# A change to a kernel

A Trainium2 kernel in Tile. Each change is traced through the code before it is run; then its result is given, and at the end why.

## The reference

~~~python
import math
import jax, jax.numpy as jnp
from jax import lax
import numpy as np
D_MODEL = 1024
BATCH = 1
SEQ = 512
DEPTH = 1
PLE_DIM = 256
HEAD_DIM = 64
A_Q_HEADS = 8
A_KV_HEADS = 2
A_GROUP = A_Q_HEADS // A_KV_HEADS
A_WINDOW = 128
B_HEADS = 8
B_PATTERNS = ((128, 1), (512, 4), (2048, 16))
N_HEADS_TOTAL = A_Q_HEADS + B_HEADS
A_Q = A_Q_HEADS * HEAD_DIM
A_KV = A_KV_HEADS * HEAD_DIM
B_W = B_HEADS * HEAD_DIM
D_IN = A_Q + 2 * A_KV + 3 * B_W
D_MIX = A_Q + B_W
D_FF = 2816
NUM_BUCKETS = 32
MAX_DISTANCE = 2048
BLOCK = 128
EPS = 1e-6
NEG_INF = -1e30
kernel_name = "hymba_swa_sink_dilated_macaron_layer"
def rms_norm(x, g):
    xf = x.astype(jnp.float32)
    y = xf * lax.rsqrt(jnp.mean(xf * xf, axis=-1, keepdims=True) + EPS)
    return (y * g.astype(jnp.float32)).astype(x.dtype)
def swiglu(x, w_gu, w_down):
    g, u = jnp.split(x @ w_gu, 2, axis=-1)
    return (jax.nn.silu(g) * u) @ w_down
def t5_bucket(dist):
    max_exact = NUM_BUCKETS // 2
    n = jnp.maximum(dist, 0)
    nf = jnp.maximum(n, 1).astype(jnp.float32)
    large = max_exact + (jnp.log(nf / max_exact) / math.log(MAX_DISTANCE / max_exact)
                         * (NUM_BUCKETS - max_exact)).astype(jnp.int32)
    large = jnp.minimum(large, NUM_BUCKETS - 1)
    return jnp.where(n < max_exact, n, large)
def banded_attention(q, k, v, rel_bias, max_dist, stride):
    n, L, hkv, grp, dh = q.shape
    bq = math.gcd(L, BLOCK)
    nb = L // bq
    nk = bq + max_dist
    pad = ((0, 0), (max_dist, 0), (0, 0), (0, 0))
    k_pad = jnp.pad(k, pad)
    v_pad = jnp.pad(v, pad)
    key_idx = jnp.arange(nb)[:, None] * bq + jnp.arange(nk)[None, :]
    kb = k_pad[:, key_idx]
    vb = v_pad[:, key_idx]
    qb = q.reshape(n, nb, bq, hkv, grp, dh)
    logits = jnp.einsum('nbqhgd,nbkhd->nbhgqk', qb, kb,
                        preferred_element_type=jnp.float32) * (dh ** -0.5)
    rel = jnp.arange(bq)[:, None] + max_dist - jnp.arange(nk)[None, :]
    bias = rel_bias[t5_bucket(rel * stride)].astype(jnp.float32)
    bias = bias.reshape(bq, nk, hkv, grp).transpose(2, 3, 0, 1)
    in_band = (rel >= 0) & (rel <= max_dist)
    key_pos = key_idx - max_dist
    valid = in_band[None] & (key_pos >= 0)[:, None, :]
    logits = jnp.where(valid[None, :, None, None], logits + bias, NEG_INF)
    m = jnp.max(logits, axis=-1)
    pr = jnp.exp(logits - m[..., None])
    s = jnp.sum(pr, axis=-1)
    o = jnp.einsum('nbhgqk,nbkhd->nbqhgd', pr, vb.astype(jnp.float32))
    o = o.reshape(n, L, hkv, grp, dh)
    m = m.transpose(0, 1, 4, 2, 3).reshape(n, L, hkv, grp)
    s = s.transpose(0, 1, 4, 2, 3).reshape(n, L, hkv, grp)
    return o, m, s
def to_classes(t, r):
    b, s = t.shape[:2]
    rest = t.shape[2:]
    t = jnp.moveaxis(t.reshape((b, s // r, r) + rest), 2, 1)
    return t.reshape((b * r, s // r) + rest)
def from_classes(t, b, r):
    n, L = t.shape[:2]
    rest = t.shape[2:]
    t = jnp.moveaxis(t.reshape((b, r, L) + rest), 1, 2)
    return t.reshape((b, L * r) + rest)
def sink_swa_gqa(q_a, k_a, v_a, sinks, rel_bias_a):
    b, s, _ = q_a.shape
    q = q_a.reshape(b, s, A_KV_HEADS, A_GROUP, HEAD_DIM)
    k = k_a.reshape(b, s, A_KV_HEADS, HEAD_DIM)
    v = v_a.reshape(b, s, A_KV_HEADS, HEAD_DIM)
    o, m, den = banded_attention(q, k, v, rel_bias_a, A_WINDOW - 1, 1)
    sink = sinks.reshape(A_KV_HEADS, A_GROUP).astype(jnp.float32)
    m_all = jnp.maximum(m, sink)
    scale = jnp.exp(m - m_all)
    total = den * scale + jnp.exp(sink - m_all)
    o = o * (scale / total)[..., None]
    return o.reshape(b, s, A_Q)
def dilated_mixture(q_b, k_b, v_b, rel_bias_b):
    b, s, _ = q_b.shape
    q = q_b.reshape(b, s, B_HEADS, 1, HEAD_DIM)
    k = k_b.reshape(b, s, B_HEADS, HEAD_DIM)
    v = v_b.reshape(b, s, B_HEADS, HEAD_DIM)
    outs, maxes, dens = [], [], []
    for window, dil in B_PATTERNS:
        o, m, den = banded_attention(to_classes(q, dil), to_classes(k, dil), to_classes(v, dil),
                                     rel_bias_b, window // dil, dil)
        outs.append(from_classes(o, b, dil))
        maxes.append(from_classes(m, b, dil))
        dens.append(from_classes(den, b, dil))
    m_stack = jnp.stack(maxes)
    m_all = jnp.max(m_stack, axis=0)
    w = jnp.exp(m_stack - m_all)
    num = jnp.sum(w[..., None] * jnp.stack(outs), axis=0)
    den_all = jnp.sum(w * jnp.stack(dens), axis=0)
    return (num / den_all[..., None]).reshape(b, s, B_W)
def setup_inputs(seed: int = 0) -> dict:
    key = jax.random.key(seed)
    ks = jax.random.split(key, 24)
    f32 = jnp.float32
    def w(k, shape, fan_in):
        return jax.random.normal(k, shape, f32) * (fan_in ** -0.5)
    def gain(k, shape):
        return 1.0 + 0.05 * jax.random.normal(k, shape, f32)
    def small(k, shape, scale=0.02):
        return scale * jax.random.normal(k, shape, f32)
    D = D_MODEL
    return {
        "x": jax.random.normal(ks[0], (BATCH, SEQ, D), f32),
        "p": jax.random.normal(ks[1], (DEPTH, BATCH, SEQ, PLE_DIM), f32),
        "rel_bias": small(ks[2], (NUM_BUCKETS, N_HEADS_TOTAL), 0.5),
        "ffn1_pre_g": gain(ks[3], (DEPTH, D)),
        "ffn1_w_gu": w(ks[4], (DEPTH, D, 2 * D_FF), D),
        "ffn1_w_down": w(ks[5], (DEPTH, D_FF, D), D_FF),
        "ffn1_post_g": gain(ks[6], (DEPTH, D)),
        "attn_pre_g": gain(ks[7], (DEPTH, D)),
        "w_in": w(ks[8], (DEPTH, D, D_IN), D),
        "b_in": small(ks[9], (DEPTH, D_IN)),
        "sinks": small(ks[10], (DEPTH, A_Q_HEADS), 0.5),
        "w_out": w(ks[11], (DEPTH, D_MIX, D), D_MIX),
        "b_out": small(ks[12], (DEPTH, D)),
        "attn_post_g": gain(ks[13], (DEPTH, D)),
        "ffn2_pre_g": gain(ks[14], (DEPTH, D)),
        "ffn2_w_gu": w(ks[15], (DEPTH, D, 2 * D_FF), D),
        "ffn2_w_down": w(ks[16], (DEPTH, D_FF, D), D_FF),
        "ffn2_post_g": gain(ks[17], (DEPTH, D)),
        "ple_pre_g": gain(ks[18], (DEPTH, D)),
        "w_ple_gate": w(ks[19], (DEPTH, D, D), D),
        "w_ple_proj": w(ks[20], (DEPTH, PLE_DIM, D), PLE_DIM),
        "ple_post_g": gain(ks[21], (DEPTH, D)),
    }
def reference(x, p, rel_bias, ffn1_pre_g, ffn1_w_gu, ffn1_w_down, ffn1_post_g,
              attn_pre_g, w_in, b_in, sinks, w_out, b_out, attn_post_g,
              ffn2_pre_g, ffn2_w_gu, ffn2_w_down, ffn2_post_g,
              ple_pre_g, w_ple_gate, w_ple_proj, ple_post_g):
    h = x
    splits = [A_Q, A_Q + A_KV, A_Q + 2 * A_KV, A_Q + 2 * A_KV + B_W, A_Q + 2 * A_KV + 2 * B_W]
    for i in range(DEPTH):
        f = swiglu(rms_norm(h, ffn1_pre_g[i]), ffn1_w_gu[i], ffn1_w_down[i])
        h = h + 0.5 * rms_norm(f, ffn1_post_g[i])
        z = rms_norm(h, attn_pre_g[i]) @ w_in[i] + b_in[i]
        q_a, k_a, v_a, q_b, k_b, v_b = jnp.split(z, splits, axis=-1)
        out_a = sink_swa_gqa(q_a, k_a, v_a, sinks[i], rel_bias[:, :A_Q_HEADS])
        out_b = dilated_mixture(q_b, k_b, v_b, rel_bias[:, A_Q_HEADS:])
        mix = jnp.concatenate([out_a, out_b], axis=-1).astype(x.dtype)
        att = mix @ w_out[i] + b_out[i]
        h = h + rms_norm(att, attn_post_g[i])
        f = swiglu(rms_norm(h, ffn2_pre_g[i]), ffn2_w_gu[i], ffn2_w_down[i])
        h = h + 0.5 * rms_norm(f, ffn2_post_g[i])
        gate = jax.nn.sigmoid(rms_norm(h, ple_pre_g[i]) @ w_ple_gate[i])
        e = p[i] @ w_ple_proj[i]
        h = h + rms_norm(gate * e, ple_post_g[i])
    return h
_drawn_inputs = setup_inputs
def setup_inputs(seed=0):
    import zlib
    import numpy as np
    out = dict(_drawn_inputs(seed))
    spreads = {}
    factors = {'sinks': 8.0,
     'ffn2_pre_g': 2.912,
     'ffn2_post_g': 4.168,
     'ple_pre_g': 19.184,
     'ple_post_g': 3.035}
    for name, (base, spread) in spreads.items():
        noise = np.random.default_rng([zlib.crc32(name.encode()), seed]).standard_normal(out[name].shape)
        drawn = base * np.exp(spread * noise) if base else spread * noise
        out[name] = __import__('jax').numpy.asarray(drawn.astype(out[name].dtype))
    for name, factor in factors.items():
        out[name] = (out[name] * factor).astype(out[name].dtype)
    return out
~~~

## The kernel

This version passes the check below. Parts that the changes do not touch are left out, as marked.

~~~python
import math
from contextlib import ExitStack
import numpy as np
import concourse.bass as bass
import concourse.tile as tile
from concourse import mybir
from concourse.masks import make_identity
from concourse._compat import with_exitstack
F32 = mybir.dt.float32
F32R = mybir.dt.float32r
AF = mybir.ActivationFunctionType
ALU = mybir.AluOpType
S, D, FF, DIN = 512, 1024, 2816, 2304
P, NT, NK, NFF = 128, 4, 8, 22
EPS = 1e-6
MASKED = -8e30
# ... lines 17 to 24 left out
def bias_constants():
    b = _buckets(512)
    out = []
    for n, far in ((640, 511), (384, 255)):
        pick = np.zeros((32, n), np.float32)
        add = np.full((8, n), MASKED, np.float32)
        for r in range(n):
# ... lines 32 to 36 left out
            if c:
                pick[b[d], r] = 8.0
                add[:, r] = 8.0 * math.log(c)
        out += [pick, add]
    return out
@with_exitstack
def hybrid_layer(ctx: ExitStack, tc: tile.TileContext, x, p, rel_bias, ffn1_pre_g, ffn1_w_gu, ffn1_w_down,
# ... lines 44 to 48 left out
    psp = ctx.enter_context(tc.tile_pool(name="ps", bufs=1, space=bass.MemoryType.PSUM))
# ... lines 50 to 54 left out
    PS = psp.tile([P, 8, 512], F32, name="banks", tag="banks")
    XH = sb([P, NK, 512], F32R, "xh")
    XL = sb([P, NK, 512], F32R, "xl")
    HB = sb([P, 2, NFF, 512], F32R, "hb")
    WR = sb([P, 8, 1024], F32R, "wr")
    RAW = sb([P, 3, 1024], F32, "raw")
    FB = sb([P, 7 * 1024], F32, "fb")
    BC = sb([P, 3, 1024], F32, "bc")
    ident = sb([P, P], F32, "ident")
    bfeat = sb([P, 18], F32, "bfeat")
# ... lines 65 to 75 left out
    def mm(o, l, r, start, stop):
        nc.tensor.matmul(o, l, r, start=start, stop=stop)
    def f32(a):
        return a.bitcast(F32)
    def ht(u):
        return (HB[:, 0, 2 * u:2 * u + 2, :].rearrange("p a b -> p (a b)"),
                HB[:, 1, 2 * u:2 * u + 2, :].rearrange("p a b -> p (a b)"))
    ring = [(WR[:, 2 * i, :], WR[:, 2 * i + 1, :]) for i in range(4)]
    W = {}
    state = {"raw": 0, "lo": nc.vector}
    def source(key):
        kind, i = key[0], key[1]
        if kind in ("g1", "u1", "g2", "u2"):
            w = ffn1_w_gu if kind[1] == "1" else ffn2_w_gu
            off = (FF if kind[0] == "u" else 0) + i * P
            return dram(w, off, [[2 * FF, P], [P * 2 * FF, NK], [1, P]])
        if kind == "z":
            return dram(w_in, i * P, [[DIN, P], [P * DIN, NK], [1, P]])
        if kind == "vb":
            return dram(w_in, 2 * i * P * DIN + VB_COL, [[DIN, P], [P * DIN, 2], [1, 512]])
        w = {"d1": ffn1_w_down, "d2": ffn2_w_down, "o": w_out, "gate": w_ple_gate, "ple": w_ple_proj}[kind]
        return dram(w, i * P * D, [[D, P], [1, D]])
    def prep(key, slot):
        hi, lo = slot
        raw = RAW[:, state["raw"] % 3, :]
        state["raw"] += 1
        src = source(key)
        dst = raw
        if key[0] in ("g1", "u1", "g2", "u2", "z"):
            dst = raw.rearrange("p (k c) -> p k c", k=NK)
        elif key[0] == "vb":
            dst = raw.rearrange("p (k c) -> p k c", k=2)
        nc.sync.dma_start(dst, src)
        nc.scalar.copy(hi, raw)
        state["lo"].tensor_tensor(lo, raw, f32(hi), op=ALU.subtract)
        W[key] = slot
    todo = []
    free = list(ring)
    retired = []
    def pump():
        while todo and free:
            prep(todo.pop(0), free.pop(0))
    def release(key):
        slot = W.pop(key)
        if not any(slot is r for r in retired):
            free.append(slot)
        pump()
    def kview(slot, k):
        return slot[0][:, k * P:(k + 1) * P], slot[1][:, k * P:(k + 1) * P]
    def wstat(o, slot, k, cols, start, stop):
        wh, wl = kview(slot, k)
        mm(o, wh, XH[:, k, cols], start, False)
        mm(o, wh, XL[:, k, cols], False, False)
        mm(o, wl, XH[:, k, cols], False, stop)
    def xstat(outs, ah, al, wh, wl, start, stop):
        n = len(outs)
        for i in range(n):
            mm(outs[i], ah, wh[:, i * 512:(i + 1) * 512], start, False)
        for i in range(n):
            mm(outs[i], ah, wl[:, i * 512:(i + 1) * 512], False, False)
        for i in range(n):
            mm(outs[i], al, wh[:, i * 512:(i + 1) * 512], False, stop)
    def slot2(i):
        return PS[:, 2 * i:2 * i + 2, :]
    def flat(a):
        return a.rearrange("p a b -> p (a b)")
    cnt = {"h": 0, "x": 0, "s": 0}
    def buf(kind):
        i = cnt[kind]
        cnt[kind] += 1
        base = {"x": 0, "h": 3}[kind] + i % 3
        return FB[:, base * 1024:(base + 1) * 1024]
    def col():
        i = cnt["s"] % 32
        cnt["s"] += 1
        return small[:, i:i + 1]
    def rstd(src, junk, half):
        ms, r = col(), col()
        nc.scalar.activation(junk, src, AF.Square, scale=1.0 / (16.0 if half else 32.0), accum_out=ms)
        nc.gpsimd.tensor_scalar(ms, ms, 4 * EPS if half else EPS, None, op0=ALU.add)
        nc.gpsimd.tensor_tensor(r, ms, neghalf, op=ALU.pow)
        return r
    def load_h(t, src=None):
        h = buf("h")
# ... lines 160 to 173 stand in the diff
    def transpose_x(t, xs, slot):
# ... lines 175 to 184 stand in the diff
    def gu_half(ffn, ff, slot, cols):
        ps = slot2(slot)
        for i, kind in enumerate("gu"):
# ... lines 188 to 193 stand in the diff
        nc.scalar.activation(sg, ps[:, 0, :], AF.Silu)
        nc.vector.tensor_tensor(sg, sg, ps[:, 1, :], op=ALU.mult)
        nc.scalar.copy(HB[:, 0, ff, :], sg)
        nc.vector.tensor_tensor(HB[:, 1, ff, :], sg, f32(HB[:, 0, ff, :]), op=ALU.subtract)
    def gu_slot(ff):
        return {0: 0, 1: 2, 2: 3}.get(ff, (ff + 2) % 4)
    def down_part(ffn, t, k, slot, w):
        cols = slice(t * P, (t + 1) * P)
        ps = slot2(slot)
        xstat([ps[:, 0, :], ps[:, 1, :]], HB[:, 0, k, cols], HB[:, 1, k, cols], w[0], w[1], k == 0, k == NFF - 1)
    halfA, halfB, full = slice(0, 256), slice(256, 512), slice(0, 512)
    HEAD_FF = 3
    todo += [("ple", 0), ("ple", 1)]
# ... lines 207 to 222 stand in the diff
        for t in range(NT):
# ... lines 224 to 229 stand in the diff
    for _ in range(2):
        prep(todo.pop(0), free.pop(0))
    xts.append(load_h(2, x))
    xss[2] = pre(2, xts[2], g_pre, buf("x"))
    xts.append(load_h(3, x))
    for t in range(NT):
        ps = slot2(t)
        for k in range(2):
            c = slice(k * 512 + t * P, k * 512 + (t + 1) * P)
            w = W[("ple", k)]
            xstat([ps[:, 0, :], ps[:, 1, :]], pT[0][:, c], pT[1][:, c], w[0], w[1], k == 0, k == 1)
# ... lines 241 to 246 stand in the diff
    def ffn(n, wait_tr, after_first, extra_slots):
# ... lines 248 to 269 stand in the diff
                down_part(n, t, k, t, W[("d" + n, k)])
            release(("d" + n, k))
# ... lines 272 to 277 stand in the diff
                    release(("d" + n, k))
            finish(t)
    rb, br = FB[0:32, 4096:4112], FB[0:18, 4224:4352]
    tabs = [(640, pick_b, add_b, 8, tbb, 5120), (384, pick_a, add_a, 0, tba, 3072)]
    def tables_load():
        nc.sync.dma_start(rb, rel_bias)
        for n, pick, add, h0, dst, base in tabs:
            nc.sync.dma_start(FB[0:32, base:base + n], pick)
            nc.sync.dma_start(FB[0:8, base + 640 if n == 384 else 4352:(base + 640 if n == 384 else 4352) + n], add)
        nc.sync.dma_start(br, b_in.rearrange("(f c) -> f c", c=P))
        nc.sync.dma_start(psink, dram(sinks, 0, [[0, P], [1, 8]]))
        nc.vector.tensor_scalar(nsink, psink, -1.0, None, op0=ALU.mult)
    def tables(slot, slot_after):
        ps = slot2(slot)
        nc.tensor.transpose(PS[:, 2 * slot_after, 0:18], br, ident[:18, :18])
        nc.vector.tensor_copy(bfeat, PS[:, 2 * slot_after, 0:18])
        for n, pick, add, h0, dst, base in tabs:
            pk, ab = FB[0:32, base:base + n], (base + 640 if n == 384 else 4352)
            ad = FB[0:8, ab:ab + n]
            for c in range(0, n, 512):
                w = min(512, n - c)
                o = ps[0:8, 0, 0:w] if w == 512 else (ps[0:8, 1, 0:w] if w == 128 else ps[0:8, 1, 128:128 + w])
                mm(o, rb[:, h0:h0 + 8], pk[:, c:c + w], True, True)
# ... lines 301 to 311 stand in the diff
        nc.scalar.activation(spare, neghalf, func)
    def first_extra():
        table_of(AF.Exp)
        free.extend([ht(0), ht(1)])
        retired.extend([free[-1], free[-2]])
        pump()
# ... lines 318 to 340 stand in the diff
            w = W[("vb", k // 2)]
# ... lines 342 to 347 stand in the diff
        rv = raw.rearrange("p (h c) -> p h c", c=64)
        vt = vtile(t)
# ... lines 350 to 359 stand in the diff
    g_pre = bcast(1, ffn2_pre_g)
    MH, ML = HB[:, 0, 6:14, :], HB[:, 1, 6:14, :]
    VAT = HB[:, 0, 4:6, :].rearrange("p a (b g s c) -> p (a b) g s c", b=2, g=2, s=2)
    qslot = [ht(9)[0], ht(9)[1]]
    kslot = [ht(7), ht(8)]
    pt_b = [(ht(10)[0], ht(10)[1]), ht(5), ht(6)]
    ptb2 = [HB[:, 1, 4, :], HB[:, 1, 5, :]]
    def heads(a):
        return a.rearrange("p (h c) -> p h c", h=2)
    def tab(s):
        if s >= 4:
            return FB[:, 6144 + (s % 2) * 512:6656 + (s % 2) * 512]
        return FB[:, 6144:7168] if s % 2 == 0 else FB[:, 5120:6144]
    def pa(s, j):
        base = (s % 2) * 4096 + j * 896
        return FB[:, base:base + 896]
    def load_tab(s):
        if s < 4:
            nc.sync.dma_start(tab(s).rearrange("p (h c) -> p h c", h=2),
                              dram(tbb, 2 * s * P * 640 + 127, [[639, P], [P * 640, 2], [1, 512]]))
        else:
            nc.sync.dma_start(tab(s).rearrange("p (h c) -> p h c", h=2),
                              dram(tba, 2 * (s - 4) * P * 384 + 127, [[383, P], [P * 384, 2], [1, 256]]))
    def z_mm(f, bank, k0, k1):
        for k in range(k0, k1):
# ... lines 385 to 406 stand in the diff
        return raw
    def va_transpose(raw, bank):
        for t in range(NT):
            nc.tensor.transpose(PS[:, bank, t * P:(t + 1) * P], raw[:, t * P:(t + 1) * P], ident)
        v = PS[:, bank, :].rearrange("p (t g c) -> p t g c", t=4, g=2)
        nc.scalar.copy(VAT[:, :, :, 0, :], v)
        nc.vector.tensor_tensor(VAT[:, :, :, 1, :], v, f32(VAT[:, :, :, 0, :]), op=ALU.subtract)
    OFFB = [0, 128, 384, 768]
    stat = {}
    def stats(n):
        i = cnt.setdefault("st", 0)
        cnt["st"] += 1
        return small[:, 32 + (i % 8) * 4:32 + (i % 8) * 4 + n]
    def qk_b(s, j):
        q, kh, kl = heads(qslot[s % 2])[:, j, :], heads(kslot[s % 2][0])[:, j, :], heads(kslot[s % 2][1])[:, j, :]
        Pm = FB[:, j * 1280:(j + 1) * 1280]
        tb = tab(s)[:, j * 512:(j + 1) * 512]
        nm, rs = stats(4), stats(4)
        for i in range(NT):
            w = max(256, (i + 1) * P)
            o = (PS[:, 3, 0:256], PS[:, 3, 256:512], PS[:, 4, 0:384], PS[:, 5, :])[i]
            qi = q[:, i * P:(i + 1) * P]
            mm(o, qi, kh[:, :w], True, False)
            mm(o, qi, kl[:, :w], False, True)
        for i in range(NT):
            o = (PS[:, 3, 0:256], PS[:, 3, 256:512], PS[:, 4, 0:384], PS[:, 5, :])[i]
            n = (i + 1) * P
            pi = Pm[:, OFFB[i]:OFFB[i] + n]
            nc.vector.tensor_tensor_reduce(out=pi, in0=o[:, :n], in1=tb[:, 384 - i * P:512], scale=-0.125,
                                           scalar=3.0e38, op0=ALU.add, op1=ALU.min, accum_out=nm[:, i:i + 1])
            nc.scalar.activation(pi, pi, AF.Exp, bias=nm[:, i:i + 1], scale=-1.0, accum_out=rs[:, i:i + 1])
        nc.vector.reciprocal(rs, rs)
        for i in range(NT):
            pi = Pm[:, OFFB[i]:OFFB[i] + (i + 1) * P]
            nc.vector.tensor_scalar(pi, pi, rs[:, i:i + 1], None, op0=ALU.mult)
    def tr_b(s, j):
        Pm = FB[:, j * 1280:(j + 1) * 1280]
        def blk(i, kb):
            return Pm[:, OFFB[i] + kb * P:OFFB[i] + (kb + 1) * P]
        hi, lo = pt_b[(2 * s + j) % 3]
        for kb, bank, base in ((0, 6, 0), (1, 7, -128), (3, 7, 0), (2, 3, -256)):
# ... lines 448 to 460 stand in the diff
        h = 2 * s + j
        o = PS[:, 2, :]
        parts = [(0, hi, 0, 512, 0), (1, hi, 512, 384, 128), (2, bh, 0, 256, 256), (3, hi, 896, 128, 384)]
        n = 0
        for kb, t, c, w, oc in parts:
            v = vtile(kb)[:, h, :, :].rearrange("p s c -> p (s c)")
# ... lines 467 to 482 stand in the diff
        h = 2 * (s - 4) + j
        q, kh, kl = heads(qslot[s % 2])[:, j, :], heads(kslot[0][0])[:, g, :], heads(kslot[0][1])[:, g, :]
        Pm = pa(s, j)
        tb = tab(s)[:, j * 256:(j + 1) * 256]
        nm, rs = stats(4), stats(4)
        es = stats(4)
        def sview(i):
            return PS[:, 4 + i // 2, (i % 2) * 256:(i % 2 + 1) * 256]
        for i in range(NT):
            k0 = max(0, i - 1) * P
            qi = q[:, i * P:(i + 1) * P]
            mm(sview(i), qi, kh[:, k0:k0 + 256], True, False)
            mm(sview(i), qi, kl[:, k0:k0 + 256], False, True)
        for i in range(NT):
# ... lines 497 to 499 left out
            nc.vector.tensor_tensor_reduce(out=pi, in0=sview(i)[:, :n], in1=tb[:, 256 - n:256], scale=-0.125,
                                           scalar=nsink[:, h:h + 1], op0=ALU.add, op1=ALU.min,
                                           accum_out=nm[:, i:i + 1])
            nc.scalar.activation(pi, pi, AF.Exp, bias=nm[:, i:i + 1], scale=-1.0, accum_out=rs[:, i:i + 1])
        nc.scalar.activation(es, nm, AF.Exp, bias=psink[:, h:h + 1])
        nc.vector.tensor_tensor(rs, rs, es, op=ALU.add)
        nc.vector.reciprocal(rs, rs)
        for i in range(NT):
            n = 128 if i == 0 else 256
            c = 0 if i == 0 else i * 256 - 128
            pi = Pm[:, c:c + n]
            nc.vector.tensor_scalar(pi, pi, rs[:, i:i + 1], None, op0=ALU.mult)
    PTA = [ht(10), ht(8)]
    def tr_a(s, n):
        blks = range(0, 4) if n == 0 else range(4, 7)
        for b in blks:
            for j in range(2):
                c = (b - blks[0]) * 256 + j * P
                nc.tensor.transpose(PS[:, 6 + c // 512, c % 512:c % 512 + P], pa(s, j)[:, b * P:(b + 1) * P], ident)
# ... lines 519 to 526 stand in the diff
            o = PS[:, 2 + i // 2, (i % 2) * 256:(i % 2 + 1) * 256]
            v = VAT[:, kb, g, :, :].rearrange("p s c -> p (s c)")
            hi, lo = PTA[0] if n < 4 else PTA[1]
            c = (n % 4) * 256
# ... lines 531 to 536 stand in the diff
        for j in range(2):
            def pick(a):
                return a.rearrange("p (i h c) -> p i h c", i=4, h=2)[:, :, j, :]
            raw = FB[j * 64:(j + 1) * 64, 2560:3072].rearrange("p (i c) -> p i c", i=4)
            nc.vector.tensor_tensor(raw, pick(ov[0:64, :]), pick(tmp), op=ALU.add)
        mix_split(s)
    wslot = [0, 2, 3, 1]
    order = [(m, 4 + m) for m in range(4)] + [(m, m - 4) for m in range(4, 8)]
    def out_part(t, m):
        ps = slot2(wslot[t])
        cols = slice(t * P, (t + 1) * P)
        w = W[("o", order[m][1])]
        xstat([ps[:, 0, :], ps[:, 1, :]], MH[:, m, cols], ML[:, m, cols], w[0], w[1], m == 0, m == 7)
    def q_at(s, f):
        return lambda b: q_evac(s, f, b)
# ... lines 552 to 568 stand in the diff
            if m % 2:
                yield
    fills = filling()
    def fill():
# ... lines 573 to 579 stand in the diff
    for n, (s, j) in enumerate(heads_b):
        qk_b(s, j)
        if j == 1 and s < 2:
            load_tab(s + 2)
        if n >= 2:
            pv_b(*heads_b[n - 2], pts.pop(n - 2))
        fill()
        if n >= 1:
            pts[n - 1] = tr_b(*heads_b[n - 1])
        fill()
    load_tab(4)
    load_tab(5)
    for s in range(4, 8):
        qk_a(s, 0)
        if s == 4:
            pv_b(*heads_b[6], pts.pop(6))
            pts[7] = tr_b(*heads_b[7])
        else:
            tr_a(s - 1, 0)
        fill()
        qk_a(s, 1)
        if s < 6:
            load_tab(s + 2)
        if s > 4:
            tr_a(s - 1, 1)
# ... lines 605 to 617 stand in the diff
    fill()
    tr_a(7, 1)
    fill()
    pv_a(7)
    fill()
# ... lines 623 to 629 stand in the diff
        ps = flat(slot2(wslot[t]))
        a = buf("x")
        nc.vector.tensor_tensor(a, ps, b_o, op=ALU.add)
        h = post(t, a, g_post, False, a, ps)
        store_h(t, h)
        xss[t] = pre(t, h, g_pre, a)
        if t >= 2:
            transpose_x(t - 2, xss.pop(t - 2), wslot[t - 2])
    for t in range(NT):
        for m in range(6 if t < 2 else 0, 8):
# ... lines 640 to 646 stand in the diff
        out_post(t)
    def tr_second(t):
        if t >= 2:
            transpose_x(t, xss.pop(t), wslot[t])
    ffn("2", tr_second, lambda: None, ring_more)
    g_post = bcast(0, ffn2_post_g)
    g_pre = bcast(1, ple_pre_g)
    def last_extra():
        table_of(AF.Sigmoid)
        free.extend([ht(0), ht(1)])
        retired.extend([free[-1], free[-2]])
        pump()
        for k in range(6):
            prep(("gate", k), ht(2 + k))
        todo.extend([("gate", 6), ("gate", 7)])
    xss = {}
    hts = {}
    def finish2(t):
        y = buf("x")
# ... lines 666 to 681 stand in the diff
        parts = [slice(0, 512), slice(512, 1024)] if t < NT - 1 else [slice(0, 512), slice(512, 768), slice(768, 1024)]
        sums = []
        for n, c in enumerate(parts):
            for k in range(NK):
# ... lines 686 to 692 stand in the diff
            nc.scalar.activation(ps[:, c], y[:, c], AF.Square, scale=1.0 / 32.0, accum_out=ms)
            nc.vector.tensor_tensor(y[:, c], y[:, c], g_ple[:, c], op=ALU.mult)
            if n == 0:
                nc.gpsimd.tensor_scalar(ms, ms, EPS, None, op0=ALU.add)
            else:
                nc.gpsimd.tensor_tensor(ms, ms, sums[-1], op=ALU.add)
            sums.append(ms)
        r = col()
        nc.gpsimd.tensor_tensor(r, sums[-1], neghalf, op=ALU.pow)
        for c in (slice(0, 512), slice(512, 1024)):
            nc.vector.scalar_tensor_tensor(h[:, c], y[:, c], r, h[:, c], op0=ALU.mult, op1=ALU.add)
            nc.sync.dma_start(out[t * P:(t + 1) * P, c], h[:, c])
_INS = ['x', 'p', 'rel_bias', 'ffn1_pre_g', 'ffn1_w_gu', 'ffn1_w_down', 'ffn1_post_g', 'attn_pre_g', 'w_in', 'b_in',
        'sinks', 'w_out', 'b_out', 'attn_post_g', 'ffn2_pre_g', 'ffn2_w_gu', 'ffn2_w_down', 'ffn2_post_g',
        'ple_pre_g', 'w_ple_gate', 'w_ple_proj', 'ple_post_g']
def build(nc, shapes):
    args, arrays = [], {}
    for name, a in shapes:
# ... lines 711 to 717 stand in the diff
    import concourse.bacc as bacc
    from concourse.bass_utils import run_bass_kernel_spmd
    named = []
    for name in _INS:
        a = np.ascontiguousarray(inputs[name])
        if name == 'p':
            a = a.reshape(S, 256)
        elif name != 'rel_bias':
            a = a.reshape(a.shape[1:])
        named.append((name, np.ascontiguousarray(a)))
    named += list(zip(('pick_b', 'add_b', 'pick_a', 'add_a'), bias_constants()))
    nc = bacc.Bacc("TRN2", target_bir_lowering=False, num_devices=1)
# ... lines 730 to 732 left out
~~~

## The check

Each version is built for the chip and then run in the instruction-level simulator with its race detector on. The run must end, and the outputs must be finite and agree with the reference within bounds. A version can fail by a data race, a semaphore race, a deadlock, NaN or inf, wrong values, a read of memory that it has not written, or a refusal by the build. The simulator fills memory that was never written with NaN and refuses most reads of bytes that still belong to an earlier tile. Tile gives a tile its slot at its first write; tiles of one tag take their slots in the order in which the code first writes them, while other ready work may be reordered; a deadlock over slots is found when the kernel is built. The race detector takes semaphore waits and drains, with what follows from them, as order. Queue order serves between TensorE's matmuls and transposes, except in the row-tile case below; on another engine it does not order a compute instruction's write after an earlier compute instruction's read, whatever the distance. It also counts as data races, when nothing orders them, two engines on one PSUM bank and 32-partition quadrant, reads included; two matmuls from different row tiles of one tiling mode into one bank and quadrant; and two Pool instructions in which different Q7 cores both read or both write the same 16 partitions, the cores being counted from each operand's start partition. A wait on an engine's compute instruction covers its earlier compute instructions. Most reads of SBUF or PSUM bytes last written under another tensor's name are refused, padding included.

## Change 1, to the kernel above

~~~diff
--- before.py
+++ after.py
@@ -160,14 +160,16 @@
         nc.sync.dma_start(h, (hd if src is None else src)[t * P:(t + 1) * P, :])
         return h
     def pre(t, h, gain, xs):
-        r = rstd(h, xs, False)
-        nc.vector.scalar_tensor_tensor(xs, h, r, gain, op0=ALU.mult, op1=ALU.mult)
+        with tc.high_priority():
+            r = rstd(h, xs, False)
+            nc.vector.scalar_tensor_tensor(xs, h, r, gain, op0=ALU.mult, op1=ALU.mult)
         return xs
     def post(t, f, gain, half, y, junk):
         h = load_h(t, x if state.get("first") else None)
-        r = rstd(f, junk, half)
-        nc.vector.tensor_tensor(y, f, gain, op=ALU.mult)
-        nc.vector.scalar_tensor_tensor(h, y, r, h, op0=ALU.mult, op1=ALU.add)
+        with tc.high_priority():
+            r = rstd(f, junk, half)
+            nc.vector.tensor_tensor(y, f, gain, op=ALU.mult)
+            nc.vector.scalar_tensor_tensor(h, y, r, h, op0=ALU.mult, op1=ALU.add)
         return h
     def store_h(t, h):
         nc.sync.dma_start(hd[t * P:(t + 1) * P, :], h)
@@ -175,10 +177,13 @@
         ps = slot2(slot)
         for k in range(NK):
             nc.tensor.transpose(ps[:, k // 4, (k % 4) * P:(k % 4 + 1) * P], xs[:, k * P:(k + 1) * P], ident)
-        v = flat(ps).rearrange("p (k c) -> p k c", k=NK)
         cols = slice(t * P, (t + 1) * P)
-        nc.scalar.copy(XH[:, :, cols], v)
-        nc.vector.tensor_tensor(XL[:, :, cols], v, f32(XH[:, :, cols]), op=ALU.subtract)
+        with tc.high_priority():
+            for i in range(2):
+                v = ps[:, i, :].rearrange("p (k c) -> p k c", k=4)
+                xh, xl = XH[:, 4 * i:4 * i + 4, cols], XL[:, 4 * i:4 * i + 4, cols]
+                nc.scalar.copy(xh, v)
+                nc.vector.tensor_tensor(xl, v, f32(xh), op=ALU.subtract)
     def bcast(i, vec, n=1024, off=0):
         nc.sync.dma_start(BC[:, i, :n], dram(vec, off, [[0, P], [1, n]]))
         return BC[:, i, :n]
@@ -188,6 +193,8 @@
             w = W[(kind + ffn, ff)]
             for k in range(NK):
                 wstat(ps[:, i, cols], w, k, cols, k == 0, k == NK - 1)
+            if i == 0 and cols.stop == 512:
+                release(("g" + ffn, ff))
     def gu_evac(ffn, ff, slot):
         ps = slot2(slot)
         sg = FB[:, 6144 + (ff % 2) * 512:6144 + (ff % 2 + 1) * 512]
@@ -207,16 +214,11 @@
     def gu_list(ffn):
         return [(kind + ffn, ff) for ff in range(NFF) for kind in "gu"]
     todo += gu_list("1") + [("d1", k) for k in range(NFF)]
-    ring_more = [ht(7), ht(8), ht(9)]
-    free.extend(ring_more)
+    ring_more = [(ht(7), 11), (ht(8), 13), (ht(9), 15), (ht(10), 17)]
+    free.extend(a for a, _ in ring_more[:3])
     praw = FB[:, 6144:7168].rearrange("p (t c) -> p t c", t=NT)
     nc.sync.dma_start(praw, p.rearrange("(t q) c -> q t c", q=P))
     state["first"] = True
-    for _ in range(2):
-        prep(todo.pop(0), free.pop(0))
-    xts = [load_h(0, x)]
-    g_pre = bcast(1, ffn1_pre_g)
-    xts.append(load_h(1, x))
     pT = ht(10)
     ps = slot2(3)
     for kk in range(2):
@@ -224,6 +226,11 @@
             nc.tensor.transpose(ps[:, kk, t * P:(t + 1) * P], praw[:, t, kk * P:(kk + 1) * P], ident)
     nc.scalar.copy(pT[0], flat(ps))
     nc.vector.tensor_tensor(pT[1], flat(ps), f32(pT[0]), op=ALU.subtract)
+    for _ in range(2):
+        prep(todo.pop(0), free.pop(0))
+    xts = [load_h(0, x)]
+    g_pre = bcast(1, ffn1_pre_g)
+    xts.append(load_h(1, x))
     xss = {}
     for t in range(2):
         xss[t] = pre(t, xts[t], g_pre, buf("x"))
@@ -241,6 +248,11 @@
         ev = (BC[:, 0, :], BC[:, 2, :])[t % 2]
         nc.scalar.copy(ev, flat(ps))
         nc.sync.dma_start(ed[t * P:(t + 1) * P, :], ev)
+        if t in (1, 2):
+            transpose_x(t - 1, xss.pop(t - 1), t - 1)
+            if t == 1:
+                xss[3] = pre(3, xts[3], g_pre, buf("x"))
+    free.append(ring_more[3][0])
     pump()
     release(("ple", 0))
     release(("ple", 1))
@@ -248,22 +260,21 @@
         wait_tr(0)
         wait_tr(1)
         for ff in range(HEAD_FF):
-            if ff == 2:
-                wait_tr(2)
             gu_half(n, ff, gu_slot(ff), halfA)
-        wait_tr(3)
+            if ff < 2:
+                wait_tr(2 + ff)
         for ff in range(NFF):
             s = gu_slot(ff)
-            if ff == 8:
-                retired.extend(extra_slots)
-                free[:] = [f for f in free if not any(f is e for e in extra_slots)]
+            for slot, until in extra_slots:
+                if ff == until:
+                    retired.append(slot)
+                    free[:] = [a for a in free if a is not slot]
             gu_half(n, ff, s, halfB if ff < HEAD_FF else full)
             gu_evac(n, ff, s)
-            release(("g" + n, ff))
             release(("u" + n, ff))
             if ff == 6:
                 after_first()
-    def down(n, extra, finish):
+    def down(n, extra, finish, between):
         last = NFF - M_LAST
         for k in range(last):
             for t in range(NT):
@@ -272,6 +283,8 @@
         extra()
         for t in range(NT):
             for k in range(last, NFF):
+                if k == NFF - 2 and t >= 2:
+                    between(t)
                 down_part(n, t, k, t, W[("d" + n, k)])
             if t == NT - 1:
                 for k in range(last, NFF):
@@ -301,11 +314,11 @@
                 nc.vector.tensor_tensor(ad[:, c:c + w], ad[:, c:c + w], o, op=ALU.add)
             nc.sync.dma_start(dst, bass.AP(tensor=ad.tensor, offset=ad.offset, ap=[ad.ap[0], [0, P], [1, n]]))
     def tr_first(t):
+        if t >= 2:
+            transpose_x(t, xss.pop(t), 1)
         if t == 3:
-            xss[3] = pre(3, xts[3], g_pre, buf("x"))
             tables_load()
-        transpose_x(t, xss.pop(t), (0, 1, 1, 1)[t])
-    ffn("1", tr_first, lambda: tables(gu_slot(7), gu_slot(8)), ring_more)
+    ffn("1", tr_first, lambda: tables(gu_slot(8), gu_slot(9)), ring_more)
     g_post = bcast(0, ffn1_post_g)
     g_pre = bcast(1, attn_pre_g)
     def table_of(func):
@@ -318,23 +331,28 @@
         for j in range(4):
             prep(("vb", j), ht(4 + j))
         todo.extend([("z", f) for f in (QB, KB, QB + 1, KB + 1, QB + 2, KB + 2, QB + 3, KB + 3, KA, VA, 0, 1, 2, 3)])
-        todo.extend([("o", f) for f in (4, 5, 6, 7)])
+        todo.extend([("o", f) for f in (6, 7, 0, 1)])
     xss = {}
     def finish1(t):
         y = buf("x")
         h = post(t, flat(slot2(t)), g_post, True, y, y)
         store_h(t, h)
         xss[t] = pre(t, h, g_pre, y)
-        if t >= 2:
-            transpose_x(t - 2, xss.pop(t - 2), t - 2)
-    down("1", first_extra, finish1)
+    def between_parts(t):
+        transpose_x(t - 2, xss.pop(t - 2), t - 2)
+    down("1", first_extra, finish1, between_parts)
     state["first"] = False
     state["lo"] = nc.gpsimd
+    def first(fn):
+        def run(*a):
+            with tc.high_priority():
+                return fn(*a)
+        return run
     bvb = bcast(2, b_in, 512, VB_COL)
     VV = HB[:, :, 0:4, :]
     def vtile(t):
         return HB[:, t % 2, 2 * (t // 2):2 * (t // 2) + 2, :].rearrange("p a (h s c) -> p (a h) s c", s=2, c=64)
-    def v_b(t):
+    def v_b(t, mid=None):
         o = PS[:, 2 * t, :]
         cols = slice(t * P, (t + 1) * P)
         for k in range(NK):
@@ -342,6 +360,11 @@
             c = slice((k % 2) * 512, (k % 2 + 1) * 512)
             mm(o, XH[:, k, cols], w[0][:, c], k == 0, False)
             mm(o, XH[:, k, cols], w[1][:, c], False, False)
+        if mid:
+            mid()
+        for k in range(NK):
+            w = W[("vb", k // 2)]
+            c = slice((k % 2) * 512, (k % 2 + 1) * 512)
             mm(o, XL[:, k, cols], w[0][:, c], False, k == NK - 1)
         raw = FB[:, 2560 + (t % 2) * 2048:2560 + (t % 2) * 2048 + 512] if False else FB[:, 2560:3072]
         nc.vector.tensor_tensor(raw, o, bvb, op=ALU.add)
@@ -350,10 +373,8 @@
         nc.scalar.copy(vt[:, :, 0, :], rv)
         nc.vector.tensor_tensor(vt[:, :, 1, :], rv, f32(vt[:, :, 0, :]), op=ALU.subtract)
     v_b(0)
-    v_b(1)
-    transpose_x(2, xss.pop(2), 2)
-    v_b(2)
-    transpose_x(3, xss.pop(3), 3)
+    v_b(1, lambda: transpose_x(2, xss.pop(2), 2))
+    v_b(2, lambda: transpose_x(3, xss.pop(3), 3))
     v_b(3)
     W.pop(("vb", 0)), W.pop(("vb", 1)), W.pop(("vb", 2)), W.pop(("vb", 3))
     g_post = bcast(0, attn_post_g)
@@ -385,22 +406,27 @@
             wstat(PS[:, bank, :], W[("z", f)], k, full, k == 0, k == NK - 1)
         if k1 == NK:
             release(("z", f))
+    OWN = [slice(0, 64), slice(64, 128)]
+    @first
     def q_evac(s, f, bank):
         q = heads(qslot[s % 2])
         for j in range(2):
-            own, other = slice(j * 64, j * 64 + 64), slice(64 - j * 64, 128 - j * 64)
-            nc.scalar.activation(q[own, j, :], PS[own, bank, :], AF.Identity, bias=bfeat[own, f:f + 1])
-            nc.vector.scalar_tensor_tensor(q[other, j, :], PS[own, bank, :], bfeat[own, f:f + 1],
-                                           f32(q[own, j, :]), op0=ALU.add, op1=ALU.subtract)
+            nc.scalar.activation(q[OWN[j], j, :], PS[OWN[j], bank, :], AF.Identity, bias=bfeat[OWN[j], f:f + 1])
+        for j in range(2):
+            nc.vector.scalar_tensor_tensor(q[OWN[1 - j], j, :], PS[OWN[j], bank, :], bfeat[OWN[j], f:f + 1],
+                                           f32(q[OWN[j], j, :]), op0=ALU.add, op1=ALU.subtract)
+    @first
     def k_evac(slot, f, bank):
         kh, kl = heads(slot[0]), heads(slot[1])
         for j in range(2):
-            own, other = slice(j * 64, j * 64 + 64), slice(64 - j * 64, 128 - j * 64)
-            nc.scalar.activation(kh[own, j, :], PS[own, bank, :], AF.Identity, bias=bfeat[own, f:f + 1])
-            nc.vector.scalar_tensor_tensor(kl[own, j, :], PS[own, bank, :], bfeat[own, f:f + 1],
-                                           f32(kh[own, j, :]), op0=ALU.add, op1=ALU.subtract)
-            for kk in (kh, kl):
-                nc.sync.dma_start(f32(kk[other, j, :]), f32(kk[own, j, :]))
+            nc.scalar.activation(kh[OWN[j], j, :], PS[OWN[j], bank, :], AF.Identity, bias=bfeat[OWN[j], f:f + 1])
+        for j in range(2):
+            nc.vector.scalar_tensor_tensor(kl[OWN[j], j, :], PS[OWN[j], bank, :], bfeat[OWN[j], f:f + 1],
+                                           f32(kh[OWN[j], j, :]), op0=ALU.add, op1=ALU.subtract)
+        for kk in (kh, kl):
+            for j in range(2):
+                nc.sync.dma_start(f32(kk[OWN[1 - j], j, :]), f32(kk[OWN[j], j, :]))
+    @first
     def va_evac(bank):
         raw = FB[:, 3072:3584]
         nc.scalar.activation(raw, PS[:, bank, :], AF.Identity, bias=bfeat[:, VA:VA + 1])
@@ -448,13 +474,10 @@
             for i in range(kb, NT):
                 c = base + i * P
                 nc.tensor.transpose(PS[:, bank, c:c + P], blk(i, kb), ident)
-        a = flat(PS[:, 6:8, :])
-        nc.scalar.copy(hi, a)
-        nc.vector.tensor_tensor(lo, a, f32(hi), op=ALU.subtract)
+        split(flat(PS[:, 6:8, :]), hi, lo)
         b = PS[:, 3, 0:256]
         bh, bl = ptb2[0][:, (j % 2) * 256:(j % 2 + 1) * 256], ptb2[1][:, (j % 2) * 256:(j % 2 + 1) * 256]
-        nc.scalar.copy(bh, b)
-        nc.vector.tensor_tensor(bl, b, f32(bh), op=ALU.subtract)
+        split(b, bh, bl)
         return hi, lo, bh, bl
     def pv_b(s, j, pt):
         hi, lo, bh, bl = pt
@@ -467,16 +490,24 @@
             for src in ((hi, lo) if kb != 2 else (bh, bl)):
                 mm(o[:, oc:oc + w], v, src[:, c:c + w], n == 0, n == 7)
                 n += 1
+        b_evac(s, j, o)
+    @first
+    def b_evac(s, j, o):
         tmp = FB[0:64, 3072 + j * 1024:3072 + j * 1024 + 512]
         raw = FB[j * 64:(j + 1) * 64, 2560:3072]
         nc.scalar.copy(tmp, o[64:128, :])
         nc.vector.tensor_tensor(raw, o[0:64, :], tmp, op=ALU.add)
         if j == 1:
             mix_split(s)
+    @first
     def mix_split(s):
         raw = FB[:, 2560:3072]
         nc.scalar.copy(MH[:, s, :], raw)
         nc.vector.tensor_tensor(ML[:, s, :], raw, f32(MH[:, s, :]), op=ALU.subtract)
+    @first
+    def split(v, hi, lo):
+        nc.scalar.copy(hi, v)
+        nc.vector.tensor_tensor(lo, v, f32(hi), op=ALU.subtract)
     BLK = [(0, 0), (1, 0), (1, 1), (2, 1), (2, 2), (3, 2), (3, 3)]
     def qk_a(s, j):
         g = (s - 4) // 2
@@ -519,8 +550,7 @@
         w = len(blks) * 256
         v = flat(PS[:, 6:8, :])[:, :w]
         hi, lo = PTA[n][0][:, :w], PTA[n][1][:, :w]
-        nc.scalar.copy(hi, v)
-        nc.vector.tensor_tensor(lo, v, f32(hi), op=ALU.subtract)
+        split(v, hi, lo)
     def pv_a(s):
         g = (s - 4) // 2
         for n, (i, kb) in enumerate(BLK):
@@ -531,6 +561,9 @@
             first = kb == max(0, i - 1)
             mm(o, v, hi[:, c:c + 256], first, False)
             mm(o, v, lo[:, c:c + 256], False, kb == i)
+        a_evac(s)
+    @first
+    def a_evac(s):
         ov = flat(PS[:, 2:4, :])
         tmp = FB[0:64, 3072:4096]
         nc.scalar.copy(tmp, ov[64:128, :])
@@ -552,17 +585,21 @@
     def k_at(slot, f):
         return lambda b: k_evac(slot, f, b)
     def va_all(bank):
-        va_transpose(va_evac(bank), bank)
+        raw = va_evac(bank)
+        return lambda: va_transpose(raw, bank)
     units = []
     for s in range(4):
         units += [(KB + s, k_at(kslot[s % 2], KB + s)), (QB + s, q_at(s, QB + s))]
     units += [(KA, k_at(kslot[0], KA)), (0, q_at(4, 0)), (VA, va_all), (1, q_at(5, 1)), (2, q_at(6, 2)), (3, q_at(7, 3))]
     def filling():
+        late = None
         for n, (f, ev) in enumerate(units):
             z_mm(f, n % 2, 0, 4)
+            if late:
+                late()
             yield
             z_mm(f, n % 2, 4, 8)
-            ev(n % 2)
+            late = ev(n % 2)
             yield
         for t, m in ([(0, m) for m in range(6)] + [(1, m) for m in range(6)]):
             out_part(t, m)
@@ -573,7 +610,7 @@
         next(fills, None)
     load_tab(0)
     load_tab(1)
-    for _ in range(6):
+    for _ in range(7):
         fill()
     heads_b = [(s, j) for s in range(4) for j in range(2)]
     pts = {}
@@ -605,13 +642,13 @@
         fill()
         if s == 4:
             pv_b(*heads_b[7], pts.pop(7))
-            prep(("o", 0), ht(0))
-            prep(("o", 1), ht(1))
+            prep(("o", 4), ht(0))
+            prep(("o", 5), ht(1))
         else:
             pv_a(s - 1)
-    ring_more = [ht(7), ht(9), ht(8), ht(10)]
-    prep(("o", 2), ring_more[0])
-    prep(("o", 3), ring_more[1])
+    ring_more = [(ht(7), 11), (ht(9), 15), (ht(8), 13), (ht(10), 17)]
+    prep(("o", 2), ring_more[0][0])
+    prep(("o", 3), ring_more[1][0])
     b_o = bcast(2, b_out)
     fill()
     tr_a(7, 0)
@@ -623,7 +660,7 @@
     table_of(AF.Silu)
     state["lo"] = nc.vector
     todo.extend(gu_list("2") + [("d2", k) for k in range(NFF)])
-    free.extend(ring_more[2:])
+    free.extend(a for a, _ in ring_more[2:])
     pump()
     xss = {}
     def out_post(t):
@@ -640,7 +677,7 @@
             out_part(t, m)
             if t == NT - 1:
                 f = order[m][1]
-                if f >= 2:
+                if f not in (4, 5):
                     release(("o", f))
                 else:
                     W.pop(("o", f))
@@ -666,16 +703,12 @@
         h = post(t, flat(slot2(t)), g_post, True, y, y)
         store_h(t, h)
         xss[t] = pre(t, h, g_pre, y)
-        if t >= 2:
-            transpose_x(t - 2, xss.pop(t - 2), t - 2)
-    down("2", last_extra, finish2)
+    down("2", last_extra, finish2, between_parts)
     g_ple = bcast(2, ple_post_g)
     es = [FB[:, 6144:7168], RAW[:, 0, :], RAW[:, 1, :], RAW[:, 2, :]]
     for t in range(NT):
         nc.sync.dma_start(es[t], ed[t * P:(t + 1) * P, :])
     for t in range(NT):
-        if t in (1, 2):
-            transpose_x(t + 1, xss.pop(t + 1), t + 1)
         ps = flat(slot2(t))
         cols = slice(t * P, (t + 1) * P)
         y, h = buf("x"), load_h(t)
@@ -686,7 +719,10 @@
                 wh, wl = W[("gate", k)]
                 mm(ps[:, c], XH[:, k, cols], wh[:, c], k == 0, False)
                 mm(ps[:, c], XH[:, k, cols], wl[:, c], False, False)
-                mm(ps[:, c], XL[:, k, cols], wh[:, c], False, k == NK - 1)
+            if t in (1, 2) and n == 1:
+                transpose_x(t + 1, xss.pop(t + 1), t + 1)
+            for k in range(NK):
+                mm(ps[:, c], XL[:, k, cols], W[("gate", k)][0][:, c], False, k == NK - 1)
             nc.scalar.activation(y[:, c], ps[:, c], AF.Sigmoid)
             nc.vector.tensor_tensor(y[:, c], y[:, c], es[t][:, c], op=ALU.mult)
             ms = col()
@@ -711,7 +747,7 @@
         args.append(nc.dram_tensor(f"in_{name}_dram", a.shape, mybir.dt.from_np(a.dtype), kind="ExternalInput").ap())
         arrays[f"in_{name}_dram"] = a
     args.append(nc.dram_tensor("out_0_dram", (S, D), F32, kind="ExternalOutput").ap())
-    with tile.TileContext(nc) as tc:
+    with tile.TileContext(nc, schedule_with_timeline_sim=True) as tc:
         hybrid_layer(tc, *args)
     return arrays
 def kernel(**inputs):
~~~

### Trace

1. The hunks, in order.
- `pre`, `post`: the same instructions under `tc.high_priority()`.
- `transpose_x`: the evacuation is split per PSUM bank.
- `gu_half`: releases the g slot early, once `cols.stop == 512`.
- `ring_more`: now pairs of slot and retirement ff, with ht(10) added.
- Startup: the `praw` transposes come first. `transpose_x(0/1)` and `pre(3)` move into the ple loop.
- `ffn`: `wait_tr` follows halves 0 and 1, and slots retire singly.
- `down`: `between(t)` at k = 20 for t >= 2.
- `tables`: PSUM slots 2 and 3.
- `v_b`: has a `mid` call, and its XL matmuls move to a second loop.
- Evacuations are wrapped by `first`; `split`, `b_evac` and `a_evac` are new.
- `filling`: a delayed VA transpose, and 7 opening fills in place of 6.
- `o` weights: 6,7,0,1 in the ring, 4,5 in ht(0)/ht(1).
- Final loop: `transpose_x(t + 1)` moves from the loop top into part n == 1.
- TileContext: a timeline scheduling option.

2. Split evacuation. `ps[:, i, :]` holds k = 4i..4i+3, because the transposes use bank `k // 4`. XH[:, 4i:4i+4, cols] matches it as [P,4,128]. ScalarE and VectorE may both read PSUM, and each VectorE instruction has one PSUM input. It closes.

3. Weight ring. Is a retired slot still holding a weight when `gu_evac` overwrites it? At the start of ff 11 at most eight keys are held, g11 to u14. ht(7) covers HB 14 and 15, and `gu_half(14)` reads its weight before `gu_evac(14)` writes. At ff 13 the last key is at most u16, against HB 16; at 15 at most u18 against 18; at 17 at most u20 against 20. Each closes the same way. ht(10) starts as pT and enters `free` only after the ple loop has read pT.

4. Startup and PSUM. `transpose_x(0)` goes to slot 0 at t = 1, after `ev` copied slot 0. `pre(3)` takes x buffer 3 % 3 = 0, and the read of xss[0] stands just before it. In `ffn("1")`, halves A sit in slots 0, 2, 3 and both later transposes use slot 1. In `ffn("2")`, t = 2 uses wslot 3 before `gu_half(2)` fills slot 3, and t = 3 uses slot 1. `tables` uses slots 2 and 3 after ff 6 in slot 0; their last users, ff 4 and 5, are evacuated.

5. `between` and `v_b`. M_LAST is left out; the call exists if the last group includes k = 20. Then t = 2 transposes xss[0] into slot 0 and t = 3 xss[1] into slot 1, both after their `finish`. In attention, `v_b(1)` is in bank 2 with the mid transpose in banks 4,5; `v_b(2)` is in bank 4 with the mid transpose in banks 6,7. The open accumulation groups are in other banks, so by the Trainium skill's page "PSUM — Partial Sum Buffer" their bits stay. `raw` FB[2560:3072] lies in x buffer 2, so the holders must be counted.

6. x-buffer count, `i % 3`. Startup pre: calls 0..3. finish1: 4..7, giving buffers 1,2,0,1. So xss[2] and xss[3] sit in buffers 0 and 1, clear of `raw`. out_post: 8..11. finish2: 12..15, giving 0,1,2,0. Final loop: 16..19, giving 1,2,0,1. No printed or left-out line after `buf` plausibly adds a call; lines 497 to 499 are inside `qk_a`, between `for i in range(NT):` and the use of `pi`.

7. Fill shift. Fill 2n+2 evacuates unit n. K2 (n = 4) is at fill 10, after `qk_b(0,1)`, since fills 8 and 9 follow `qk_b(0,0)`. K3 at 14 follows `qk_b(1,1)`; KA at 18 follows `qk_b(2,1)`; q5 at 24 follows `qk_b(3,1)`; q7 at 28 follows `qk_a(5,1)`. VA evacuates at 22 and transposes at 23; only `tr_b` lies between, and it does not write FB[3072:3584]. The transposes are in bank 0, and unit 12 takes that bank at fill 25. Output parts start at fill 29, in s = 6. Parts m = 4,5 come at fill 31, after `pv_a(5)`. Fill 32 uses banks 4,5 after `qk_a(7,1)`. All close.

8. `o` weights. Parts m = 0,1 use o4, o5, prepared at s == 4 in ht(0)/ht(1), after `pv_b` of head 7 last read `vtile`. o6, o7, o0, o1 follow the releases of units 10..13, the last at fill 28. The end pops 4 and 5 and releases the others. It closes.

9. Final loop. Which buffer holds xss[2] when `transpose_x(2)` is issued? In finish2, `y = buf("x")` for t = 2 is call 14, buffer 2: FB[2048:3072]; `xss[t] = pre(t, h, g_pre, y)` leaves the normalised row block there. In the final loop at t = 1, `y, h = buf("x"), load_h(t)` is call 17, and 17 % 3 = 2: the same columns. Part n = 0 runs first: `nc.scalar.activation(y[:, c], ps[:, c], AF.Sigmoid)` writes FB[2048:2560], then the products with `es` and `g_ple` write it again. Only in part n = 1 does `transpose_x(t + 1, xss.pop(t + 1), t + 1)` read xs[:, 0:1024]. Transposes k = 0..3 therefore read gate times e times gain of rows 128..255.

10. Does a line close that? Before the change the transpose stood at the top of the iteration, ahead of any write of y. Tile tracks the write then the read in code order, so the read waits for the sigmoid and the products; priority cannot turn this round. At t = 2 it repeats: y is call 18, buffer 0, and xss[3] is call 15, buffer 0. Nothing saves a copy.

11. Effect. XH and XL for rows 256..511 get wrong k = 0..3, half of the contraction of `rms_norm(h) @ w_ple_gate`. The values are finite, since sigmoid times finite numbers is finite. The true normalised input carries the gain scaled by 19.184, so the gates of those rows move widely, and `ple_post_g` scaled by 3.035 passes that into the output.

12. Remaining places. `first` inside `pv_a` is a local name and does not touch the decorator. `q_evac` and `k_evac` keep each operand's partitions. Reads of overwritten bytes within FB are initialised and ordered, so they raise no race or NaN. The forecast is a clean build and run with wrong values in the last two row blocks, certain on every schedule.

Verdict before the run: it gives wrong values (chance of passing: 3 in 100).

### Result

The version gave wrong values.

~~~text
output 0 (1, 512, 1024): relative error 3.595e-01 (under 2e-2 is asked for); farthest at (0, 509, 442): 0.5988601446151733 for -19.33051872253418
~~~

## Trying a fix

Step 9 found this fault. The relative error 3.595e-01 exceeds 2e-2; farthest row 509 belongs to xss[3], whose buffer 0 is overwritten by y at t = 2 before the n == 1 transpose. Moving it to n == 0 retains the new matmul split.

~~~diff
--- before.py
+++ after.py
@@ -720,5 +720,5 @@
                 mm(ps[:, c], XH[:, k, cols], wh[:, c], k == 0, False)
                 mm(ps[:, c], XH[:, k, cols], wl[:, c], False, False)
-            if t in (1, 2) and n == 1:
+            if t in (1, 2) and n == 0:
                 transpose_x(t + 1, xss.pop(t + 1), t + 1)
             for k in range(NK):
~~~

With n == 0 the eight transposes precede the sigmoid, the first write of y, so calls 14 and 15 are read intact. They write slot t + 1, while the open group lies in slot t, and XH and XL change only in the next row block. No buf call, slot or weight moves. The remaining risk is a smaller value fault elsewhere that the large error hid; the recount of the other x buffers finds none. Chance of passing: 93 in 100.

The patched version passed the check.

The run confirms that the final loop was the fault and that the message named no second one; the patched version was not run on a chip. The patch cures it: both blocks are transposed before `y` is first written. It gives up the later place in part 1, so of that iteration's matmuls only the sixteen of part 0 that read `XH` precede the transposes. Another place to mend is `y`, which could take a buffer whose block is already transposed.

## Why change 1 failed

The deciding rule comes from the code: Tile keeps the write before the read because the code writes them in that order, so synchronisation guards the wrong order as faithfully as the right one. Before the change the same rotation of `buf("x")` was harmless, because the transpose stood at the loop top, ahead of every write of `y`.

A chip would compute the same wrong data (not run).

The trace in hindsight. Steps 9 and 10 decided it, on the call count of step 6. The recount gives the same buffers for calls 4 to 7 and 12 to 15, and the fill numbers of step 7 hold as well. Step 5 rested on the left-out M_LAST, and step 6 partly on a guess that left-out lines add no `buf` call. The first result reports finite wrong values and no race, as steps 11 and 12 expected. The patched version passes with the ring, fill and PSUM changes still in place, so none of them fails this check, though no run tested one of them alone.

To carry over. When a read of a buffer from a hand-rotated ring is moved later in a loop, count the ring calls through to that iteration and check that no write between the old and new places lands in the same buffer.
